# GDN head loop: per-token key norm moved from a TensorE column sum to a ScalarE square-accumulate over the transposed keys

A Trainium2 kernel in raw Bass, reviewed for correctness before it was run.

## The reference

~~~python
import math
import jax, jax.numpy as jnp
from jax import lax
import numpy as np
D_MODEL = 1024
BATCH = 1
SEQ = 512
DEPTH = 1
MEM_LEN = 256
EPS = 1e-6
CONV_K = 4
GDN_HEADS = 8
GDN_DK = 128
GDN_DV = 128
GDN_DIM = GDN_HEADS * GDN_DV
GDN_CHUNK = 64
GDN_COLS = 4 * GDN_DIM + 2 * GDN_HEADS
SSM_DIM = D_MODEL
SSM_HEADDIM = 64
SSM_HEADS = SSM_DIM // SSM_HEADDIM
SSM_GROUPS = 2
SSM_HPG = SSM_HEADS // SSM_GROUPS
SSM_STATE = 128
SSM_CHUNK = 128
SSM_BC = SSM_GROUPS * SSM_STATE
SSM_COLS = 2 * SSM_DIM + 2 * SSM_BC + SSM_HEADS
MIX_DIM = GDN_DIM + SSM_DIM
IN_COLS = GDN_COLS + SSM_COLS
MEM_HEADS = 4
MEM_HEADDIM = D_MODEL // MEM_HEADS
D_FF = 4 * D_MODEL
kernel_name = "hybrid_gdn_ssd_parallel_heads_memxattn"
def rmsnorm(x, w):
    xf = x.astype(jnp.float32)
    y = xf * lax.rsqrt(jnp.mean(xf * xf, axis=-1, keepdims=True) + EPS)
    return (y * w.astype(jnp.float32)).astype(x.dtype)
def l2norm(x):
    return x * lax.rsqrt(jnp.sum(x * x, axis=-1, keepdims=True) + EPS)
def causal_depthwise_conv(x, w, b=None):
    K, C = w.shape
    xp = jnp.pad(x, ((0, 0), (K - 1, 0), (0, 0)))
    y = lax.conv_general_dilated(xp, w[:, None, :].astype(x.dtype), window_strides=(1,),
                                 padding='VALID', dimension_numbers=('NWC', 'WIO', 'NWC'),
                                 feature_group_count=C)
    if b is not None:
        y = y + b.astype(x.dtype)
    return y
def gated_delta_rule_chunked(q, k, v, g, beta):
    Bsz, T, H, Dk = q.shape
    Dv = v.shape[-1]
    C = GDN_CHUNK
    N = T // C
    q = l2norm(q) * (Dk ** -0.5)
    k = l2norm(k)
    def chunks(t):
        return t.reshape(Bsz, N, C, H, -1).transpose(0, 3, 1, 2, 4)
    q, k, v = chunks(q), chunks(k), chunks(v)
    g = g.reshape(Bsz, N, C, H).transpose(0, 3, 1, 2)
    beta = beta.reshape(Bsz, N, C, H).transpose(0, 3, 1, 2)
    g_cs = jnp.cumsum(g, axis=-1)
    causal = jnp.tril(jnp.ones((C, C), dtype=bool))
    strict = jnp.tril(jnp.ones((C, C), dtype=bool), -1)
    decay = jnp.exp(jnp.where(causal, g_cs[..., :, None] - g_cs[..., None, :], -jnp.inf))
    k_beta = k * beta[..., None]
    v_beta = v * beta[..., None]
    Lmat = jnp.where(strict, jnp.einsum('bhncd,bhnsd->bhncs', k_beta, k) * decay, 0.0)
    Amat = Lmat + jnp.eye(C, dtype=jnp.float32)
    rhs = jnp.concatenate([v_beta, k_beta * jnp.exp(g_cs)[..., None]], axis=-1)
    sol = lax.linalg.triangular_solve(Amat, rhs, left_side=True, lower=True, unit_diagonal=True)
    u = sol[..., :Dv]
    w = sol[..., Dv:]
    attn_intra = jnp.einsum('bhncd,bhnsd->bhncs', q, k) * decay
    q_dec = q * jnp.exp(g_cs)[..., None]
    k_dec = k * jnp.exp(g_cs[..., -1:] - g_cs)[..., None]
    chunk_decay = jnp.exp(g_cs[..., -1])
    def step(S, inp):
        qd, kd, u_c, w_c, a_c, cd = inp
        v_new = u_c - jnp.einsum('bhcd,bhde->bhce', w_c, S)
        o = jnp.einsum('bhcd,bhde->bhce', qd, S) + jnp.einsum('bhcs,bhse->bhce', a_c, v_new)
        S = S * cd[..., None, None] + jnp.einsum('bhcd,bhce->bhde', kd, v_new)
        return S, o
    mv = lambda t: jnp.moveaxis(t, 2, 0)
    S0 = jnp.zeros((Bsz, H, Dk, Dv), jnp.float32)
    _, o = lax.scan(step, S0, (mv(q_dec), mv(k_dec), mv(u), mv(w), mv(attn_intra), mv(chunk_decay)))
    return o.transpose(1, 0, 3, 2, 4).reshape(Bsz, T, H, Dv)
def gdn_mixer(p, conv_w, a_log, dt_bias, norm_w):
    Bsz, T, _ = p.shape
    qkv = jax.nn.silu(causal_depthwise_conv(p[..., :3 * GDN_DIM], conv_w))
    z = p[..., 3 * GDN_DIM:4 * GDN_DIM]
    b_raw = p[..., 4 * GDN_DIM:4 * GDN_DIM + GDN_HEADS].astype(jnp.float32)
    a_raw = p[..., 4 * GDN_DIM + GDN_HEADS:].astype(jnp.float32)
    qkv = qkv.astype(jnp.float32)
    q = qkv[..., :GDN_DIM].reshape(Bsz, T, GDN_HEADS, GDN_DK)
    k = qkv[..., GDN_DIM:2 * GDN_DIM].reshape(Bsz, T, GDN_HEADS, GDN_DK)
    v = qkv[..., 2 * GDN_DIM:].reshape(Bsz, T, GDN_HEADS, GDN_DV)
    beta = jax.nn.sigmoid(b_raw)
    g = -jnp.exp(a_log.astype(jnp.float32)) * jax.nn.softplus(a_raw + dt_bias.astype(jnp.float32))
    o = gated_delta_rule_chunked(q, k, v, g, beta)
    zf = z.astype(jnp.float32).reshape(Bsz, T, GDN_HEADS, GDN_DV)
    o = rmsnorm(o, norm_w) * jax.nn.silu(zf)
    return o.reshape(Bsz, T, GDN_DIM).astype(p.dtype)
def ssd_chunked(x, dt, A, Bm, Cm):
    Bsz, T, H, P = x.shape
    L = SSD_L = SSM_CHUNK
    Nc = T // L
    G, J, N = SSM_GROUPS, SSM_HPG, SSM_STATE
    xdt = (x * dt[..., None]).reshape(Bsz, Nc, L, G, J, P)
    a = (dt * A).reshape(Bsz, Nc, L, H).transpose(0, 3, 1, 2)
    Bc = Bm.reshape(Bsz, Nc, L, G, N)
    Cc = Cm.reshape(Bsz, Nc, L, G, N)
    a_cs = jnp.cumsum(a, axis=-1)
    causal = jnp.tril(jnp.ones((L, L), dtype=bool))
    seg = jnp.exp(jnp.where(causal, a_cs[..., :, None] - a_cs[..., None, :], -jnp.inf))
    CB = jnp.einsum('bclgn,bcsgn->bgcls', Cc, Bc)
    scores = seg.reshape(Bsz, G, J, Nc, L, L) * CB[:, :, None]
    y_diag = jnp.einsum('bgjcls,bcsgjp->bclgjp', scores, xdt)
    decay_states = jnp.exp(a_cs[..., -1:] - a_cs).reshape(Bsz, G, J, Nc, L)
    states = jnp.einsum('bclgn,bgjcl,bclgjp->bcgjpn', Bc, decay_states, xdt)
    chunk_decay = jnp.exp(a_cs[..., -1]).reshape(Bsz, G, J, Nc)
    def step(h, inp):
        st, dec = inp
        return h * dec[..., None, None] + st, h
    h0 = jnp.zeros((Bsz, G, J, P, N), jnp.float32)
    _, prev = lax.scan(step, h0, (jnp.moveaxis(states, 1, 0), jnp.moveaxis(chunk_decay, 3, 0)))
    prev = jnp.moveaxis(prev, 0, 1)
    y_off = jnp.einsum('bclgn,bcgjpn,bgjcl->bclgjp', Cc, prev,
                       jnp.exp(a_cs).reshape(Bsz, G, J, Nc, L))
    return (y_diag + y_off).reshape(Bsz, T, H, P)
def ssd_mixer(p, conv_w, conv_b, a_log, dt_bias, d_skip, norm_w):
    Bsz, T, _ = p.shape
    z = p[..., :SSM_DIM]
    xbc = jax.nn.silu(causal_depthwise_conv(p[..., SSM_DIM:2 * SSM_DIM + 2 * SSM_BC], conv_w, conv_b))
    dt_raw = p[..., 2 * SSM_DIM + 2 * SSM_BC:].astype(jnp.float32)
    xbc = xbc.astype(jnp.float32)
    xs = xbc[..., :SSM_DIM].reshape(Bsz, T, SSM_HEADS, SSM_HEADDIM)
    Bm = xbc[..., SSM_DIM:SSM_DIM + SSM_BC].reshape(Bsz, T, SSM_GROUPS, SSM_STATE)
    Cm = xbc[..., SSM_DIM + SSM_BC:].reshape(Bsz, T, SSM_GROUPS, SSM_STATE)
    dt = jax.nn.softplus(dt_raw + dt_bias.astype(jnp.float32))
    A = -jnp.exp(a_log.astype(jnp.float32))
    y = ssd_chunked(xs, dt, A, Bm, Cm) + xs * d_skip.astype(jnp.float32)[:, None]
    yg = (y.reshape(Bsz, T, SSM_DIM) * jax.nn.silu(z.astype(jnp.float32)))
    yg = yg.reshape(Bsz, T, SSM_GROUPS, SSM_DIM // SSM_GROUPS)
    yg = yg * lax.rsqrt(jnp.mean(yg * yg, axis=-1, keepdims=True) + EPS)
    yg = yg.reshape(Bsz, T, SSM_DIM) * norm_w.astype(jnp.float32)
    return yg.astype(p.dtype)
def memory_cross_attention(h, m, wq, wk, wv, wo):
    Bsz, T, _ = h.shape
    M = m.shape[1]
    q = (h @ wq).reshape(Bsz, T, MEM_HEADS, MEM_HEADDIM)
    k = (m @ wk).reshape(Bsz, M, MEM_HEADS, MEM_HEADDIM)
    v = (m @ wv).reshape(Bsz, M, MEM_HEADS, MEM_HEADDIM)
    s = jnp.einsum('bthd,bmhd->bhtm', q, k).astype(jnp.float32) * (MEM_HEADDIM ** -0.5)
    pr = jax.nn.softmax(s, axis=-1).astype(v.dtype)
    o = jnp.einsum('bhtm,bmhd->bthd', pr, v).reshape(Bsz, T, D_MODEL)
    return o @ wo
def _inv_softplus_dt(key, n):
    dt = jnp.exp(jax.random.uniform(key, (n,), minval=math.log(1e-3), maxval=math.log(1e-1)))
    return dt + jnp.log(-jnp.expm1(-dt))
def setup_inputs(seed: int = 0) -> dict:
    key = jax.random.key(seed)
    ks = jax.random.split(key, 26)
    nrm = lambda k, shape, s: jax.random.normal(k, shape, jnp.float32) * s
    gain = lambda k, n: 1.0 + 0.02 * jax.random.normal(k, (n,), jnp.float32)
    return {
        "x": nrm(ks[0], (BATCH, SEQ, D_MODEL), 1.0),
        "mem": nrm(ks[1], (BATCH, MEM_LEN, D_MODEL), 1.0),
        "norm1_w": gain(ks[2], D_MODEL),
        "w_in": nrm(ks[3], (D_MODEL, IN_COLS), D_MODEL ** -0.5),
        "gdn_conv_w": nrm(ks[4], (CONV_K, 3 * GDN_DIM), CONV_K ** -0.5),
        "gdn_a_log": jnp.log(jax.random.uniform(ks[5], (GDN_HEADS,), minval=1.0, maxval=16.0)),
        "gdn_dt_bias": _inv_softplus_dt(ks[6], GDN_HEADS),
        "gdn_norm_w": gain(ks[7], GDN_DV),
        "ssm_conv_w": nrm(ks[8], (CONV_K, SSM_DIM + 2 * SSM_BC), CONV_K ** -0.5),
        "ssm_conv_b": nrm(ks[9], (SSM_DIM + 2 * SSM_BC,), 0.02),
        "ssm_a_log": jnp.log(jax.random.uniform(ks[10], (SSM_HEADS,), minval=1.0, maxval=16.0)),
        "ssm_dt_bias": _inv_softplus_dt(ks[11], SSM_HEADS),
        "ssm_d": gain(ks[12], SSM_HEADS),
        "ssm_norm_w": gain(ks[13], SSM_DIM),
        "w_out": nrm(ks[14], (MIX_DIM, D_MODEL), MIX_DIM ** -0.5),
        "norm2_w": gain(ks[15], D_MODEL),
        "mem_norm_w": gain(ks[16], D_MODEL),
        "wq_mem": nrm(ks[17], (D_MODEL, D_MODEL), D_MODEL ** -0.5),
        "wk_mem": nrm(ks[18], (D_MODEL, D_MODEL), D_MODEL ** -0.5),
        "wv_mem": nrm(ks[19], (D_MODEL, D_MODEL), D_MODEL ** -0.5),
        "wo_mem": nrm(ks[20], (D_MODEL, D_MODEL), D_MODEL ** -0.5),
        "norm3_w": gain(ks[21], D_MODEL),
        "w_up": nrm(ks[22], (D_MODEL, D_FF), D_MODEL ** -0.5),
        "w_down": nrm(ks[23], (D_FF, D_MODEL), D_FF ** -0.5),
        "final_norm_w": gain(ks[24], D_MODEL),
    }
def reference(x, mem, norm1_w, w_in, gdn_conv_w, gdn_a_log, gdn_dt_bias, gdn_norm_w,
              ssm_conv_w, ssm_conv_b, ssm_a_log, ssm_dt_bias, ssm_d, ssm_norm_w, w_out,
              norm2_w, mem_norm_w, wq_mem, wk_mem, wv_mem, wo_mem, norm3_w, w_up, w_down,
              final_norm_w):
    m = rmsnorm(mem, mem_norm_w)
    for _ in range(DEPTH):
        h = rmsnorm(x, norm1_w)
        p = h @ w_in
        o_a = gdn_mixer(p[..., :GDN_COLS], gdn_conv_w, gdn_a_log, gdn_dt_bias, gdn_norm_w)
        o_b = ssd_mixer(p[..., GDN_COLS:], ssm_conv_w, ssm_conv_b, ssm_a_log, ssm_dt_bias,
                        ssm_d, ssm_norm_w)
        x = x + jnp.concatenate([o_a, o_b], axis=-1) @ w_out
        x = x + memory_cross_attention(rmsnorm(x, norm2_w), m, wq_mem, wk_mem, wv_mem, wo_mem)
        u = jax.nn.relu(rmsnorm(x, norm3_w) @ w_up)
        x = x + (u * u) @ w_down
    return rmsnorm(x, final_norm_w)
_drawn_inputs = setup_inputs
def setup_inputs(seed=0):
    import zlib
    import numpy as np
    out = dict(_drawn_inputs(seed))
    spreads = {}
    factors = {'gdn_norm_w': 8.0,
     'ssm_conv_b': 3.402,
     'ssm_d': 7.774,
     'ssm_norm_w': 4.547,
     'norm2_w': 8.0,
     'mem_norm_w': 8.0,
     'norm3_w': 9.615,
     'final_norm_w': 8.214}
    for name, (base, spread) in spreads.items():
        noise = np.random.default_rng([zlib.crc32(name.encode()), seed]).standard_normal(out[name].shape)
        drawn = base * np.exp(spread * noise) if base else spread * noise
        out[name] = __import__('jax').numpy.asarray(drawn.astype(out[name].dtype))
    for name, factor in factors.items():
        out[name] = (out[name] * factor).astype(out[name].dtype)
    return out
~~~

## The kernel before

This version passed the check below.

Parts that the change does not touch are left out, as marked.

~~~python
from contextlib import ExitStack
import concourse.bass as bass
import numpy as np
from concourse import mybir
F32 = mybir.dt.float32
F32R = mybir.dt.float32r
BF16 = mybir.dt.bfloat16
ALU = mybir.AluOpType
ACT = mybir.ActivationFunctionType
AX = mybir.AxisListType
P = 128
D = 1024
T = 512
M = 256
KT = D // P
TT = T // P
MT = M // P
HALF = 512
EPS = 1e-6
TAPS = 4
HG = 8
GDN = HG * P
GDN_COLS = 4 * GDN + 2 * HG
HS = 16
HP = 64
XT = D // P
GROUPS = 2
BC = GROUPS * P
HEADS = HG + HS
MIX = (GDN + D) // P
FF = 4 * D
FT = FF // P
AH = 4
HD = D // AH
LEVELS = 7
SLOTS = 4
RAW_SLOTS = 2
SLAB = 1024
S_GDN = 0
S_BC = S_GDN + 4 * HG
S_XZ = S_BC + 4
S_OUT = S_XZ + 2 * XT
S_MEM = S_OUT + MIX
S_WO = S_MEM + 3 * KT
S_UP = S_WO + KT
S_DOWN = S_UP + FT
S_END = S_DOWN + FT
MEM_ORDER = ([("k", 0), ("k", 1), ("k", 2), ("k", 3), ("q", 0), ("k", 4), ("k", 5), ("q", 1), ("k", 6), ("k", 7)]
             + [("v", 0), ("v", 1), ("v", 2), ("q", 2), ("v", 3), ("v", 4), ("v", 5), ("q", 3), ("v", 6), ("v", 7)]
             + [("q", 4), ("q", 5), ("q", 6), ("q", 7)])
MEM_FIRST = 20
MEM_FILL = [[20], [21], [22, 23], []]
def mem_made(pos):
    return sum(w != "v" for w, _ in MEM_ORDER[:pos])
C_ID, C_TRI, C_ONES, C_VEC, C_MASK = 0, 1, 2, 3, 4
NCONST = C_MASK + LEVELS
V_CB, V_NW, V_GN, VROWS = 0, 12, 20, 21
G_G, G_NEG, G_NEXP, G_DEC, G_CD, G_BETA, KINDS = 0, 1, 2, 3, 4, 5, 6
NORM_TILES = 4 * TT + MT
# ... lines 60 to 79 left out
def layer(nc, a, out):
    with ExitStack() as ctx:
        def sb(name, shape, dt=F32):
            return ctx.enter_context(nc.sbuf_tensor(name, shape, dt))
        def sem(name):
            return ctx.enter_context(nc.semaphore(name))
        B = [ctx.enter_context(nc.psum_tensor(f"bank{i}", [P, HALF], F32)) for i in range(8)]
# ... lines 87 to 94 left out
        x0 = x0_scope.enter_context(nc.sbuf_tensor("x0", [P, TT, D], F32))
# ... lines 96 to 100 left out
        gT_hi = gT_scope.enter_context(nc.sbuf_tensor("gT_hi", [HEADS, T], F32R))
        gT_lo = gT_scope.enter_context(nc.sbuf_tensor("gT_lo", [HEADS, T], F32R))
# ... lines 103 to 106 left out
        def mb(name, shape, dt=F32, where=ctx):
            return where.enter_context(nc.sbuf_tensor(name, shape, dt))
# ... lines 109 to 114 left out
        dcol = mb("dcol", [P, XT], where=inner)
        gates = mb("gates", [P, HEADS, KINDS, TT], where=inner)
        cacc = mb("cacc", [P, 2, T], where=inner)
        bcA = mb("bcA", [P, 4, T], where=inner)
        gdn = ExitStack()
        qA = mb("qA", [P, T], where=gdn)
        kA = mb("kA", [P, T], where=gdn)
        vA = mb("vA", [P, T], where=gdn)
        cwB = mb("cwB", [P, 2, 12], where=gdn)
        colB = mb("colB", [P, 2, KINDS, TT], where=gdn)
        selB = mb("selB", [HEADS, 2], F32R, gdn)
        br2B = mb("br2B", [P, 2, 2, TT], where=gdn)
        ssA = mb("ssA", [P, 3, TT], where=gdn)
        sqW = mb("sqW", [P, T], where=gdn)
        start = ExitStack()
        rows_g = mb("rows_g", [96, P], where=start)
        rows_s = mb("rows_s", [48, P], where=start)
        rows_v = mb("rows_v", [VROWS, P], where=start)
        wsm = mb("wsm", [P, KT, 32], where=start)
        wsm_hi = mb("wsm_hi", [P, KT, 32], F32R, start)
        wsm_lo = mb("wsm_lo", [P, KT, 32], F32R, start)
        brow = mb("brow", [P, HEADS], where=start)
        arow = mb("arow", [P, HEADS], where=start)
        graw = mb("graw", [32, T], where=start)
        gr = mb("gr", [P, TT, 32], where=start)
# ... lines 140 to 193 left out
        a_hi = mb("a_hi", [P, 4, T], F32R)
        a_lo = mb("a_lo", [P, 4, T], F32R)
        sq_out = mb("sq_out", [P, HALF])
        sm = mb("sm", [P, 2, 4, TT])
        names = """
        par_in cst_in n_row mem_in xr_in out_done
        slab_hi slab_ready slab_used
        n_sq n_add n_mean n_root n_rstd n_xn n_tr n_hi n_lo
        rows_tr rows_cp wsm_hi_ok wsm_lo_ok gate_mm gate_cp gate_raw gate_dve gate_act gate_cs gates_ok
        gT_tr gT_hi_ok gT_lo_ok
        d_cols d_cw d_sse d_rec d_br d_nb d_kb d_qd d_kd d_u d_at d_v d_off d_n1 d_m d_inv d_r d_s d_o2q d_oz d_fe d_fr mix_done
        d_tap a_tap a_silu z_done
        pe_ss pe_g pe_gm pe_kk pe_kq pe_kt pe_vt pe_mt pe_x pe_n pe_ks pe_v pe_s pe_o pe_f pe_fb
        a_eg a_dt a_q2 a_rinv a_x a_m a_v a_o2 a_k2 a_rf
        as_tap ds_tap as_silu zs_done pb_tr pb_cb ab_tok db_cb
        ds_cw ds_cols ds_bcur ds_xdt ds_xdd ds_cd ds_sc ds_h ds_y1 ds_mix
        ps_g ps_m ps_x ps_st ps_y as_eg as_dt as_sq ds_sq
        gn_sum gn_mean gn_root gn_rec
        cut_hi cut_lo row_done x_add kq_ok vm_ok
        at_s at_max at_neg at_exp at_rec at_pn at_tr at_prt at_pv at_o
        up_relu up_sq fin_y
        """.split()
        S = {n: sem(n) for n in names}
        x_in = [sem(f"x_in{t}") for t in range(TT)]
        raw_in = [sem(f"raw_in{j}") for j in range(RAW_SLOTS)]
        block = ctx.enter_context(nc.Block())
# ... lines 220 to 229 left out
        def _(sp):
            w_in_v = a["w_in"].rearrange("(k p) n -> p k n", p=P)
            def slab(s, j, src):
# ... lines 233 to 236 left out
                sp.dma_start(dst, src).then_inc(raw_in[j % RAW_SLOTS], 16)
            def cols(w, c0):
                return w[:, :, bass.ds(c0, P)]
            def rows(w, r0):
# ... lines 241 to 320 left out
        def _(pe):
# ... lines 322 to 389 left out
            def gate_sums():
                pe.wait_ge(S["gate_cs"], 1)
                gsrc = gt[:, 5].rearrange("p c h -> p (c h)")
                mm(B[7][:, P:P + TT * HEADS], tri, gsrc, start=True, stop=True)
                mm(B[7][:, 2 * P:2 * P + TT * HEADS], ones, gsrc, start=True, stop=True).then_inc(S["gate_mm"], 1)
            for x in range(32):
                if x == 4:
# ... lines 397 to 412 left out
            def gdn_iter(h, a_, b, par, dense, inv, chain):
# ... lines 414 to 429 left out
                            if k == 0:
                                if j == 0:
                                    pe.wait_ge(S["d_tap"], 9 * HG)
                                elif j == 1:
                                    pe.wait_ge(S["z_done"], HG)
                                else:
                                    pe.wait_ge(S["ds_tap"], 3 * (j - 1))
                            dense_k(S_BC + j, j, B[j % 2], k)
                        else:
                            if k == 0:
                                pe.wait_ge(S["ds_tap"], 3 * (3 + j))
                            dense_k(S_XZ + j, j, B[j], k)
                def ss():
                    pe.wait_ge(S["a_k2"], a_ + 1)
                    need(pe, S["mix_done"], a_ - 1)
                    for c in range(TT):
                        m = mm(B[5][:, c:c + 1], chunk(sqW, c), ones[:, 0:1], start=True, stop=True)
                    m.then_inc(S["pe_ss"], 1)
                def gsum():
                    pe.wait_ge(S["d_cols"], a_ + 1)
                    need(pe, S["d_v"], a_)
                    if isinstance(a_, int) and a_ == 0:
                        pe.wait_ge(S["gT_hi_ok"], 1)
                        pe.wait_ge(S["gT_lo_ok"], 1)
                    sel = selB[:, pa:pa + 1].to_broadcast([HEADS, P])
                    mm(B[7][:], sel, gT_hi[:], start=True, stop=False, skip_group_check=True)
                    mm(B[7][:], sel, gT_lo[:], start=False, stop=False, skip_group_check=True).then_inc(S["pe_g"], 1)
                def mask():
                    pe.wait_ge(S["a_eg"], a_ + 1)
                    mm(B[7][:], negm[:, 0, :], negm[:, 1:, :].rearrange("p c t -> p (c t)"), start=False,
                       stop=True, skip_group_check=True).then_inc(S["pe_gm"], 1)
                def kk():
                    need(pe, S["a_x"], 6 * a_)
                    pe.wait_ge(S["a_silu"], 3 * a_ + 2)
                    for c in range(TT):
                        m = mm(chunk(B[2], c), chunk(kA, c), chunk(kA, c), start=True, stop=True)
                    m.then_inc(S["pe_kk"], 1)
                def kq():
                    need(pe, S["d_m"], 6 * a_)
                    for c in range(TT):
                        m = mm(chunk(B[3], c), chunk(kA, c), chunk(qA, c), start=True, stop=True)
                    m.then_inc(S["pe_kq"], 1)
                def kt():
                    need(pe, S["d_inv"], a_)
                    for c in range(TT):
                        m = nc.tensor.transpose(chunk(B[4], c), chunk(kA, c), ident)
                    m.then_inc(S["pe_kt"], 1)
                def vt():
                    pe.wait_ge(S["a_dt"], a_ + 1)
                    pe.wait_ge(S["a_silu"], 3 * a_ + 3)
                    for c in range(TT):
                        m = nc.tensor.transpose(chunk(B[7], c), chunk(vA, c), ident)
                    m.then_inc(S["pe_vt"], 1)
                def mt(l):
                    if l == 0:
                        pe.wait_ge(S["d_n1"], a_ + 1)
                        pe.wait_ge(S["d_kd"], a_ + 1)
                    else:
                        pe.wait_ge(S["d_m"], 6 * a_ + l)
                        pe.wait_ge(S["a_m"], 6 * a_ + l)
                    for c in range(TT):
                        m = nc.tensor.transpose(chunk(B[4], c), chunk(nW if l == 0 else mW, c), ident)
                    m.then_inc(S["pe_mt"], 1)
                def xm(l):
                    pe.wait_ge(S["d_off"], 7 * a_ + l + 1)
                    if l == 1:
                        pe.wait_ge(S["a_m"], 6 * a_ + 1)
                        pe.wait_ge(S["d_u"], a_ + 1)
                    else:
                        pe.wait_ge(S["d_m"], 6 * a_ + l - 1)
                        pe.wait_ge(S["a_x"], 6 * a_ + l - 1)
                    for c in range(TT):
                        m = mm(B[2][:, c * HP:(c + 1) * HP], chunk(u_off[:, l % 2, :], c), even_blocks(chunk(mW, c), l),
                               start=True, stop=True)
                    m.then_inc(S["pe_x"], 1)
                def nn(l):
                    pe.wait_ge(S["a_x"], 6 * a_ + l)
                    if l == 1:
                        pe.wait_ge(S["d_at"], a_ + 1)
                    else:
                        pe.wait_ge(S["a_m"], 6 * a_ + l)
                        pe.wait_ge(S["d_m"], 6 * a_ + l - 1)
                    for c in range(TT):
                        half = slice(c * HP, (c + 1) * HP)
                        m = mm(B[3][:, half], chunk(nW, c), xW[:, half], start=True, stop=True)
                    m.then_inc(S["pe_n"], 1)
                def ks(c):
                    pe.wait_ge(S["d_s"], 3 * b + c)
                    mm(B[5][:, 0:P], chunk(kB[:, pb, :], c), stS[:], start=True, stop=True).then_inc(S["pe_ks"], 1)
                def vv(c):
                    if c == 0:
                        pe.wait_ge(S["d_inv"], b + 1)
                        pe.wait_ge(S["d_v"], b + 1)
                        if inv:
                            pe.wait_ge(S["d_sse"], a_ + 1)
                        else:
                            need(pe, S["mix_done"], b)
                        rhs = chunk(vB[:, pb, :], 0)
                    else:
                        pe.wait_ge(S["d_r"], 3 * b + c)
                        rhs = rR[:]
                    mm(B[5][:, 0:P], chunk(nB[:, pb, :], c), rhs, start=True, stop=True).then_inc(S["pe_v"], 1)
                def oo(c):
                    if c == 0:
                        need(pe, S["d_oz"], b)
                        pe.wait_ge(S["d_at"], b + 1)
                    else:
                        mm(chunk(B[6], c), stS[:], chunk(qdB[:, pb, :], c), start=True, stop=False)
                    pe.wait_ge(S["a_v"], 4 * b + c + 1)
                    m = mm(chunk(B[6], c), vN[:], chunk(atB[:, pb, :], c), start=(c == 0), stop=True)
                    if c < TT - 1:
                        mm(B[5][:, 0:P], chunk(kdB[:, pb, :], c), vN[:], start=True, stop=True).then_inc(S["pe_s"], 1)
                    else:
                        m.then_inc(S["pe_o"], 1)
                def fsum():
                    pe.wait_ge(S["d_o2q"], b + 1)
                    for c in range(TT):
                        m = mm(B[5][:, c:c + 1], chunk(sqW, c), cst[:, C_VEC, 0:1], start=True, stop=True)
                    m.then_inc(S["pe_f"], 1)
                def fb():
                    pe.wait_ge(S["d_fr"], b + 1)
                    for c in range(TT):
                        m = mm(chunk(B[5], c), fW[:, 2, c:c + 1].to_broadcast([P, P]), ident, start=True, stop=True)
                    m.then_inc(S["pe_fb"], 1)
                def b_tr():
                    pe.wait_ge(S["a_x"], 6 * HG)
                    pe.wait_ge(S["d_m"], 6 * HG)
                    pe.wait_ge(S["as_silu"], 2)
# ... lines 558 to 560 left out
                        m.then_inc(S["pb_tr"], 1)
                def cb_mm():
                    pe.wait_ge(S["d_inv"], HG)
                    pe.wait_ge(S["ab_tok"], 1)
                    pe.wait_ge(S["as_silu"], 4)
                    for g in range(GROUPS):
                        for c in range(TT):
                            m = mm(chunk(B[4 - 2 * g], c), chunk(bcA[:, g, :], c), chunk(bcA[:, 2 + g, :], c), start=True, stop=True)
                        m.then_inc(S["pb_cb"], 1)
                I = lambda f, *x: f(*x) if inv else None
                C = lambda f, *x: f(*x) if chain else None
                E = lambda f: f() if dense == "xz" else None
                I(ss); I(gsum); I(kk); D(1)
                I(kq); I(kt); C(vv, 0); E(b_tr); D(1)
                I(mask); C(oo, 0); D(1)
                C(ks, 1); D(2)
                I(vt); C(vv, 1); D(2)
                I(mt, 0); C(oo, 1); D(1)
                I(xm, 1); C(ks, 2); D(2)
                I(nn, 1); C(vv, 2); D(1)
                I(xm, 2); I(mt, 1); C(oo, 2); D(2)
                I(nn, 2); C(ks, 3); E(cb_mm); D(2)
                I(xm, 3); I(mt, 2); C(vv, 3); D(2)
                I(nn, 3); C(oo, 3); D(2)
                I(xm, 4); I(mt, 3); D(2)
                I(nn, 4); C(fsum); D(2)
# ... lines 587 to 599 left out
            def ssd_iter(j, i, par, dense, ssd_):
                pi = 1 - par
                steps = iter(range(16))
                def D(n):
                    if not dense:
                        return
                    for _ in range(n):
# ... lines 607 to 612 left out
                        dense_k(S_XZ + 2 * j + u, (2 * par + u), B[u], k)
                def gsum(hh):
                    bank = B[7] if hh == 0 else B[2]
                    if hh == 0:
# ... lines 617 to 809 left out
        def _(act):
            A = nc.scalar.activation
            def norm_sq(batch, i, src, dump):
                g = batch[1] + i
                for f in range(2):
                    need(act, S["n_sq"], 2 * g + f)
                    A(dump, src[:, f * HALF:(f + 1) * HALF], ACT.Square,
                      accum_out=stat[:, f, g:g + 1]).then_inc(S["n_sq"], 1)
            def norm_root(batch, i):
                g = batch[1] + i
# ... lines 820 to 890 left out
            def gdn_iter(h, a_, b, par, dense, inv, chain):
                pa, pb = 1 - par, par
                def eg_():
                    act.wait_ge(S["pe_g"], a_ + 1)
                    need(act, S["d_qd"], a_)
                    A(eg[:], B[7][:], ACT.Exp).then_inc(S["a_eg"], 1)
                def dt():
                    act.wait_ge(S["pe_gm"], a_ + 1)
                    act.wait_ge(S["d_cols"], a_ + 1)
                    need(act, S["d_u"], a_)
                    need(act, S["d_at"], a_)
                    for c in range(TT):
                        m = A(chunk(dt_, c), chunk(B[7], c), ACT.Exp, bias=colB[:, pa, G_NEG, c:c + 1])
                    m.then_inc(S["a_dt"], 1)
                def q2():
                    act.wait_ge(S["a_silu"], 3 * a_ + 1)
                    need(act, S["d_o2q"], a_ - 1)
                    A(q_sqB[:, pa, :], qA[:], ACT.Square, scale=float(np.sqrt(EPS) * P)).then_inc(S["a_q2"], 1)
                def rinv():
                    act.wait_ge(S["d_sse"], a_ + 1)
                    need(act, S["d_v"], a_)
                    A(ssA[:, 1, :], ssA[:, 0, :], ACT.Sqrt).then_inc(S["a_rinv"], 1)
                def v(c):
                    act.wait_ge(S["pe_v"], 4 * b + c + 1)
                    A(vN[:], B[5][:, 0:P], ACT.Copy, scale=br2B[:, pb, 0, c:c + 1]).then_inc(S["a_v"], 1)
                def m_(l):
                    act.wait_ge(S["pe_mt"], 7 * a_ + l + 1)
                    A((nW if l else mW)[:], B[4][:], ACT.Copy).then_inc(S["a_m"], 1)
                def x_(l):
                    act.wait_ge(S["pe_x"], 6 * a_ + l)
                    A(xW[:], B[2][:, 0:TT * HP], ACT.Copy).then_inc(S["a_x"], 1)
                def o2():
                    act.wait_ge(S["pe_o"], b + 1)
                    A(sqW[:], B[6][:], ACT.Square).then_inc(S["a_o2"], 1)
                def rf():
                    act.wait_ge(S["d_fe"], b + 1)
                    A(fW[:, 1, :], fW[:, 0, :], ACT.Sqrt).then_inc(S["a_rf"], 1)
                def tap(t):
                    act.wait_ge(S["slab_used"], 4 * h + t + 1)
                    act.wait_ge(S["d_cw"], h + 1)
                    need(act, S["a_silu"], 3 * h + t - 1)
                    A(cacc[:, t % 2, :], B[t % 2][:], ACT.Copy, scale=cwB[:, par, 9 + t:10 + t]).then_inc(S["a_tap"], 1)
                def silu(t):
                    act.wait_ge(S["d_tap"], 9 * h + 3 * t + 3)
                    if inv:
                        act.wait_ge(S[("pe_kq", "pe_kt", "pe_vt")[t]], a_ + 1)
                        if t < 2:
                            act.wait_ge(S[("d_qd", "d_kb")[t]], a_ + 1)
                        if t == 0:
                            act.wait_ge(S["a_q2"], a_ + 1)
                    A((qA, kA, vA)[t][:], cacc[:, t % 2, :], ACT.Silu).then_inc(S["a_silu"], 1)
                def k2():
                    act.wait_ge(S["a_silu"], 3 * h + 2)
                    if chain:
                        act.wait_ge(S["pe_f"], b + 1)
                    if inv:
                        act.wait_ge(S["pe_ss"], a_ + 1)
                    A(sqW[:], kA[:], ACT.Square).then_inc(S["a_k2"], 1)
                def z():
                    act.wait_ge(S["slab_used"], 4 * h + 4)
                    A(mix[:, bass.ds(h, 1), :].rearrange("p o t -> p (o t)"), B[1][:], ACT.Silu).then_inc(S["z_done"], 1)
                I = lambda f, *x: f(*x) if inv else None
                C = lambda f, *x: f(*x) if chain else None
                H = lambda f, *x: f(*x) if dense == "head" else None
                def tap_(t):
                    if dense == "head":
                        tap(t)
                    elif dense == "bc":
                        conv_tap(t)
                def silu_(t):
                    if dense == "head":
                        silu(t)
                    elif dense == "bc":
                        bc_silu(t)
                def W(j):
                    if dense == "head":
                        w_cut(S_GDN // 4 + h + 1, j)
                    elif dense == "bc":
                        w_cut(S_XZ // 4, j)
                I(eg_); C(v, 0); I(dt); I(q2); I(rinv)
                if dense == "xz":
                    conv_tap(3)
                    w_cut(S_XZ // 4, 3)
                C(v, 1); I(m_, 0)
                if dense == "xz":
                    bc_silu(3)
                    b_copy()
                I(x_, 1); C(v, 2); tap_(0)
                if not inv and not chain:
                    gate_exp()
                I(x_, 2); I(m_, 1); W(0)
                I(x_, 3); I(m_, 2); C(v, 3); tap_(1); C(o2)
                if dense == "xz":
                    x0_tap()
                I(x_, 4); I(m_, 3); W(1); C(rf); silu_(0)
                I(x_, 5); I(m_, 4); silu_(1); H(k2)
                if not inv and not chain:
                    act.wait_ge(S["gT_tr"], 1)
                    A(gT_hi[:], B[7][0:HEADS, :], ACT.Copy).then_inc(S["gT_hi_ok"], 1)
                tap_(2); W(2)
                I(x_, 6); I(m_, 5); silu_(2); H(z)
                if dense == "head":
                    W(3)
            def b_copy():
                act.wait_ge(S["d_qd"], HG)
                act.wait_ge(S["d_kb"], HG)
                for g in range(GROUPS):
                    act.wait_ge(S["pb_tr"], g + 1)
# ... lines 999 to 1018 left out
            gdn_iter(None, None, HG - 1, 1, "xz", False, True)
            act.wait_ge(S["mix_done"], HG)
            def out_hi(i, j):
                k = 4 * i + j
                tile_hi(S_OUT, i, j, lambda k: mix[:, k, :], None if k < HG else vec[:, V_NW + k - HG:V_NW + k - HG + 1])
            def ssd_iter(j, i, par, dense, ssd_, ring=None):
                pi = 1 - par
                def eg_(hh):
                    act.wait_ge(S["ps_g"], 2 * i + hh + 1)
                    need(act, S["ps_y"], i)
                    A(egS[:, hh, :], (B[7], B[2])[hh][:], ACT.Exp).then_inc(S["as_eg"], 1)
                def dt(hh):
                    act.wait_ge(S["ps_m"], 2 * i + hh + 1)
                    act.wait_ge(S["ds_cols"], i + 1)
# ... lines 1033 to 1050 left out
                def square(k):
                    act.wait_ge(S["ds_mix"], k + 1)
                    need(act, S["ds_sq"], k + 1)
                    A(y_sq, mix[:, bass.ds(HG + k, 1), :].rearrange("p o t -> p (o t)"), ACT.Square).then_inc(S["as_sq"], 1)
                if ssd_ and dense:
                    eg_(0); eg_(1); dt(0); dt(1)
# ... lines 1057 to 1097 left out
            for hd in range(AH):
# ... lines 1099 to 1101 left out
                for t in range(TT):
                    A(pr[:, hd % 2, t, :], B[2 + t // 2][:, (t % 2) * M:(t % 2 + 1) * M], ACT.Exp,
                      bias=sm[:, hd % 2, 1, t:t + 1], scale=float(HD) ** -0.5,
                      accum_out=sm[:, hd % 2, 2, t:t + 1]).then_inc(S["at_exp"], 1)
                if hd == 0:
                    values_out()
# ... lines 1108 to 1148 left out
        def _(dve):
            V = nc.vector
# ... lines 1151 to 1186 left out
            def add_residual(seg, s_end, t, scale=None):
# ... lines 1188 to 1191 left out
                for f in range(2):
                    x = x_res[:, t, f * HALF:(f + 1) * HALF]
                    need(dve, S["x_add"], 8 * (seg - 1) + 2 * t + f + 1)
                    if scale is None:
                        TTn(x, x, B[2 * t + f][:], ALU.add).then_inc(S["x_add"], 1)
                    else:
                        V.scalar_tensor_tensor(out=x, in0=B[2 * t + f][:], scalar=scale, in1=x,
                                               op0=ALU.mult, op1=ALU.add).then_inc(S["x_add"], 1)
            def product_norm(batch, seg, s_end, scale=lambda t: None):
                for i in range(TT):
# ... lines 1202 to 1265 left out
            def tap(acc, bank, w, sem_, n0, d):
                if d > 1:
                    dve.wait_ge(sem_, n0 + d - 1)
                V.scalar_tensor_tensor(out=acc[:, d:], in0=bank[:, 0:T - d], scalar=w(TAPS - 1 - d), in1=acc[:, d:],
                                       op0=ALU.mult, op1=ALU.add).then_inc(sem_, 1)
            def gdn_iter(h, a_, b, par, dense, inv, chain):
                pa, pb = 1 - par, par
                def cw():
                    V.tensor_copy(cwB[:, par, :], cw_g[:].rearrange("p (x h) -> p x h", h=HG)[:, :, bass.ds(h, 1)]
                                  .rearrange("p x o -> p (x o)")).then_inc(S["d_cw"], 1)
                def cols():
                    V.tensor_copy(selB[:, pa:pa + 1], cst[0:HEADS, C_ID, bass.ds(a_, 1)])
                    V.tensor_copy(colB[:, pa, :, :].rearrange("p k c -> p (k c)"),
                                  gates[:, bass.ds(a_, 1), :, :].rearrange("p o k c -> p (o k c)")).then_inc(S["d_cols"], 1)
                def ss():
                    dve.wait_ge(S["pe_ss"], a_ + 1)
                    need(dve, S["a_rinv"], a_)
                    V.tensor_scalar(ssA[:, 0, :], B[5][:, 0:TT], EPS, None, ALU.add).then_inc(S["d_sse"], 1)
                    dve.wait_ge(S["d_sse"], a_ + 1)
                    V.reciprocal(ssA[:, 2, :], ssA[:, 0, :]).then_inc(S["d_rec"], 1)
                    dve.wait_ge(S["d_rec"], a_ + 1)
                    dve.wait_ge(S["d_cols"], a_ + 1)
                    need(dve, S["a_v"], 4 * (a_ - 1))
                    TTn(br2B[:, pa, 0, :], ssA[:, 2, :], colB[:, pa, G_BETA, :], ALU.mult).then_inc(S["d_br"], 1)
                    dve.wait_ge(S["d_br"], a_ + 1)
                    V.tensor_scalar(br2B[:, pa, 1, :], br2B[:, pa, 0, :], -1.0, None, ALU.mult).then_inc(S["d_nb"], 1)
                def kb():
                    dve.wait_ge(S["a_silu"], 3 * a_ + 2)
                    need(dve, S["pe_o"], a_ - 1)
                    V.tensor_copy(kB[:, pa, :], kA[:]).then_inc(S["d_kb"], 1)
                def qd():
                    dve.wait_ge(S["a_eg"], a_ + 1)
                    TTn(qdB[:, pa, :], qA[:], eg[:], ALU.mult).then_inc(S["d_qd"], 1)
                def kd():
                    dve.wait_ge(S["pe_kt"], a_ + 1)
                    TTn(kdB[:, pa, :].rearrange("p (c d) -> p c d", c=TT), B[4][:].rearrange("p (c d) -> p c d", c=TT),
                        bcast(colB[:, pa, G_DEC, :], P), ALU.mult).then_inc(S["d_kd"], 1)
                def u():
                    dve.wait_ge(S["pe_kk"], a_ + 1)
                    dve.wait_ge(S["a_dt"], a_ + 1)
                    dve.wait_ge(S["d_nb"], a_ + 1)
                    for c in range(TT):
                        m = V.scalar_tensor_tensor(out=chunk(u_neg, c), in0=chunk(B[2], c), scalar=br2B[:, pa, 1, c:c + 1],
                                                   in1=chunk(dt_, c), op0=ALU.mult, op1=ALU.mult)
                    m.then_inc(S["d_u"], 1)
                def off(l):
                    dve.wait_ge(S["d_u"], a_ + 1)
                    need(dve, S["pe_x"], 6 * a_ + max(l - 2, 0))
# ... lines 1314 to 1317 left out
                def n1():
                    dve.wait_ge(S["d_off"], 7 * a_ + 1)
                    need(dve, S["pe_n"], 6 * a_)
                    TTn(nW[:].rearrange("p (c t) -> p c t", c=TT), u_off[:, 0, :].rearrange("p (c t) -> p c t", c=TT),
                        ident.unsqueeze(1).to_broadcast([P, TT, P]), ALU.add).then_inc(S["d_n1"], 1)
                def at():
                    dve.wait_ge(S["pe_kq"], a_ + 1)
                    TTn(atB[:, pa, :], B[3][:], dt_[:], ALU.mult).then_inc(S["d_at"], 1)
                def vb():
                    dve.wait_ge(S["pe_vt"], a_ + 1)
                    dve.wait_ge(S["a_rinv"], a_ + 1)
                    TTn(vB[:, pa, :].rearrange("p (c d) -> p c d", c=TT), B[7][:].rearrange("p (c d) -> p c d", c=TT),
                        bcast(ssA[:, 1, :], P), ALU.mult).then_inc(S["d_v"], 1)
                def m_(l):
                    dve.wait_ge(S["pe_n"], 6 * a_ + l)
                    if l == 1:
                        dve.wait_ge(S["a_m"], 6 * a_ + 1)
                    else:
                        dve.wait_ge(S["d_m"], 6 * a_ + l - 1)
                    even = even_blocks(mW[:], l)
                    TTn(even, even, B[3][:, 0:TT * HP].rearrange("p (b w) -> p b w", w=1 << l), ALU.add).then_inc(S["d_m"], 1)
                def inverse():
                    dve.wait_ge(S["pe_mt"], 7 * a_ + 7)
                    V.tensor_copy(nB[:, pa, :], B[4][:]).then_inc(S["d_inv"], 1)
                def r(c):
                    dve.wait_ge(S["pe_ks"], 3 * b + c)
                    V.scalar_tensor_tensor(out=rR[:], in0=B[5][:, 0:P], scalar=colB[:, pb, G_NEXP, c:c + 1],
                                           in1=chunk(vB[:, pb, :], c), op0=ALU.mult, op1=ALU.add).then_inc(S["d_r"], 1)
                def s(c):
                    dve.wait_ge(S["pe_s"], 3 * b + c + 1)
                    if c == 0:
                        V.tensor_copy(stS[:], B[5][:, 0:P]).then_inc(S["d_s"], 1)
                    else:
                        dve.wait_ge(S["d_s"], 3 * b + c)
                        V.scalar_tensor_tensor(out=stS[:], in0=stS[:], scalar=colB[:, pb, G_CD, c:c + 1], in1=B[5][:, 0:P],
                                               op0=ALU.mult, op1=ALU.add).then_inc(S["d_s"], 1)
                def mixb():
                    return mix[:, bass.ds(b, 1), :].rearrange("p o t -> p (o t)")
                def o2q():
                    dve.wait_ge(S["a_o2"], b + 1)
                    dve.wait_ge(S["a_q2"], b + 1)
                    TTn(sqW[:], sqW[:], q_sqB[:, pb, :], ALU.add).then_inc(S["d_o2q"], 1)
                def oz_():
                    dve.wait_ge(S["a_o2"], b + 1)
                    dve.wait_ge(S["z_done"], b + 1)
                    need(dve, S["mix_done"], b)
                    V.scalar_tensor_tensor(out=oz[:], in0=B[6][:], scalar=vec[:, V_GN:V_GN + 1], in1=mixb(),
                                           op0=ALU.mult, op1=ALU.mult).then_inc(S["d_oz"], 1)
                def fe():
                    dve.wait_ge(S["pe_f"], b + 1)
                    V.tensor_scalar(fW[:, 0, :], B[5][:, 0:TT], EPS * EPS * P, None, ALU.add).then_inc(S["d_fe"], 1)
                def fr():
                    dve.wait_ge(S["a_rf"], b + 1)
                    V.reciprocal(fW[:, 2, :], fW[:, 1, :]).then_inc(S["d_fr"], 1)
                def mx_():
                    dve.wait_ge(S["pe_fb"], b + 1)
                    dve.wait_ge(S["d_oz"], b + 1)
                    TTn(mixb(), oz[:], B[5][:], ALU.mult).then_inc(S["mix_done"], 1)
                def conv(t, d):
                    if dense == "head":
                        if d == 1:
                            dve.wait_ge(S["a_tap"], 3 * h + t + 1)
                        tap(cacc[:, t % 2, :], B[t % 2], lambda x: cwB[:, par, 3 * x + t:3 * x + t + 1], S["d_tap"], 9 * h + 3 * t, d)
                    elif dense == "bc":
                        if d == 1:
                            dve.wait_ge(S["as_tap"], t + 1)
                        tap(cacc[:, t % 2, :], B[t % 2], lambda x: cw_s[:, 12 * x + 8 + t:12 * x + 9 + t], S["ds_tap"], 3 * t, d)
                I = lambda f, *x: f(*x) if inv else None
                C = lambda f, *x: f(*x) if chain else None
                H = lambda f, *x: f(*x) if dense == "head" else None
                I(cols); H(cw); I(ss); I(kb); I(qd); I(kd)
                C(s, 0); C(r, 1)
                if dense == "xz":
                    dve.wait_ge(S["as_tap"], 4)
                    for d in range(1, TAPS):
                        tap(cacc[:, 1, :], B[1], lambda x: cw_s[:, 12 * x + 11:12 * x + 12], S["ds_tap"], 9, d)
                I(u); I(off, 0); I(n1); I(at); C(s, 1); I(off, 1)
                I(vb); C(r, 2); I(off, 2); I(m_, 1)
                conv(0, 1); C(s, 2); I(off, 3); I(m_, 2)
                conv(0, 2); C(r, 3); conv(0, 3)
                if not inv and not chain:
                    gate_tail()
                    for i in range(MT):
# ... lines 1401 to 1426 left out
            def square_sum(k):
                dve.wait_ge(S["as_sq"], k + 1)
                acc = gsq[:, bass.ds(k // 4, 1), :].rearrange("p o t -> p (o t)")
                dve.wait_ge(S["ds_sq"], k + 1)
                TTn(acc, acc, y_sq, ALU.add).then_inc(S["ds_sq"], 1)
            def out_lo(i, j):
                k = 4 * i + j
                tile_lo(0, i, j, lambda k: mix[:, k, :], None if k < HG else vec[:, V_NW + k - HG:V_NW + k - HG + 1])
            def ssd_iter(j, i, par, dense, ssd_):
# ... lines 1436 to 1481 left out
                if ssd_:
# ... lines 1483 to 1493 left out
                    V.scalar_tensor_tensor(out=y1, in0=xA[:, pi, :], scalar=cwS[:, pi, 5:6], in1=B[6][:],
                                           op0=ALU.mult, op1=ALU.add).then_inc(S["ds_y1"], 1)
                    dve.wait_ge(S["ds_y1"], i + 1)
                    dve.wait_ge(S["zs_done"], i + 1)
# ... lines 1498 to 1574 left out
PAR_DMAS = 14
N_SLABS = S_END
INPUTS = ["x", "mem", "norm1_w", "w_in", "gdn_conv_w", "gdn_a_log", "gdn_dt_bias", "gdn_norm_w", "ssm_conv_w",
          "ssm_conv_b", "ssm_a_log", "ssm_dt_bias", "ssm_d", "ssm_norm_w", "w_out", "norm2_w", "mem_norm_w",
          "wq_mem", "wk_mem", "wv_mem", "wo_mem", "norm3_w", "w_up", "w_down", "final_norm_w"]
def kernel(**inputs):
# ... lines 1581 to 1588 left out
    for name, arr in host.items():
        arrays[f"in_{name}"] = arr
        aps[name] = nc.dram_tensor(f"in_{name}", arr.shape, mybir.dt.from_np(arr.dtype), kind="ExternalInput").ap()
    out = nc.dram_tensor("out_0", (1, T, D), F32, kind="ExternalOutput").ap()
# ... lines 1593 to 1596 left out
~~~

## The change

The sum of squares of each key vector is now taken from the transposed keys that `kt` already places in bank 4. ScalarE squares each 128-column chunk with `accum_out` into a new row of `ssA`. This removes the square of `kA` into `sqW`, the four one-column matmuls into bank 5, and their two semaphores. The transpose now comes ahead of the key-query product, and VectorE's key copy comes ahead of the norm work, so that the new chain starts early.

~~~diff
--- before.py
+++ after.py
@@ -123,9 +123,10 @@
         cwB = mb("cwB", [P, 2, 12], where=gdn)
         colB = mb("colB", [P, 2, KINDS, TT], where=gdn)
         selB = mb("selB", [HEADS, 2], F32R, gdn)
         br2B = mb("br2B", [P, 2, 2, TT], where=gdn)
-        ssA = mb("ssA", [P, 3, TT], where=gdn)
+        ssA = mb("ssA", [P, 4, TT], where=gdn)
+        k_sq = mb("k_sq", [P, P], where=gdn)
         sqW = mb("sqW", [P, T], where=gdn)
         start = ExitStack()
         rows_g = mb("rows_g", [96, P], where=start)
         rows_s = mb("rows_s", [48, P], where=start)
@@ -202,10 +203,10 @@
         rows_tr rows_cp wsm_hi_ok wsm_lo_ok gate_mm gate_cp gate_raw gate_dve gate_act gate_cs gates_ok
         gT_tr gT_hi_ok gT_lo_ok
         d_cols d_cw d_sse d_rec d_br d_nb d_kb d_qd d_kd d_u d_at d_v d_off d_n1 d_m d_inv d_r d_s d_o2q d_oz d_fe d_fr mix_done
         d_tap a_tap a_silu z_done
-        pe_ss pe_g pe_gm pe_kk pe_kq pe_kt pe_vt pe_mt pe_x pe_n pe_ks pe_v pe_s pe_o pe_f pe_fb
-        a_eg a_dt a_q2 a_rinv a_x a_m a_v a_o2 a_k2 a_rf
+        pe_g pe_gm pe_kk pe_kq pe_kt pe_vt pe_mt pe_x pe_n pe_ks pe_v pe_s pe_o pe_f pe_fb
+        a_eg a_dt a_q2 a_rinv a_x a_m a_v a_o2 a_ss a_rf
         as_tap ds_tap as_silu zs_done pb_tr pb_cb ab_tok db_cb
         ds_cw ds_cols ds_bcur ds_xdt ds_xdd ds_cd ds_sc ds_h ds_y1 ds_mix
         ps_g ps_m ps_x ps_st ps_y as_eg as_dt as_sq ds_sq
         gn_sum gn_mean gn_root gn_rec
@@ -438,14 +439,8 @@
                         else:
                             if k == 0:
                                 pe.wait_ge(S["ds_tap"], 3 * (3 + j))
                             dense_k(S_XZ + j, j, B[j], k)
-                def ss():
-                    pe.wait_ge(S["a_k2"], a_ + 1)
-                    need(pe, S["mix_done"], a_ - 1)
-                    for c in range(TT):
-                        m = mm(B[5][:, c:c + 1], chunk(sqW, c), ones[:, 0:1], start=True, stop=True)
-                    m.then_inc(S["pe_ss"], 1)
                 def gsum():
                     pe.wait_ge(S["d_cols"], a_ + 1)
                     need(pe, S["d_v"], a_)
                     if isinstance(a_, int) and a_ == 0:
@@ -519,12 +514,9 @@
                 def vv(c):
                     if c == 0:
                         pe.wait_ge(S["d_inv"], b + 1)
                         pe.wait_ge(S["d_v"], b + 1)
-                        if inv:
-                            pe.wait_ge(S["d_sse"], a_ + 1)
-                        else:
-                            need(pe, S["mix_done"], b)
+                        need(pe, S["mix_done"], b)
                         rhs = chunk(vB[:, pb, :], 0)
                     else:
                         pe.wait_ge(S["d_r"], 3 * b + c)
                         rhs = rR[:]
@@ -569,10 +561,10 @@
                         m.then_inc(S["pb_cb"], 1)
                 I = lambda f, *x: f(*x) if inv else None
                 C = lambda f, *x: f(*x) if chain else None
                 E = lambda f: f() if dense == "xz" else None
-                I(ss); I(gsum); I(kk); D(1)
-                I(kq); I(kt); C(vv, 0); E(b_tr); D(1)
+                I(gsum); I(kk); D(1)
+                I(kt); I(kq); C(vv, 0); E(b_tr); D(1)
                 I(mask); C(oo, 0); D(1)
                 C(ks, 1); D(2)
                 I(vt); C(vv, 1); D(2)
                 I(mt, 0); C(oo, 1); D(1)
@@ -918,10 +910,17 @@
                     A((nW if l else mW)[:], B[4][:], ACT.Copy).then_inc(S["a_m"], 1)
                 def x_(l):
                     act.wait_ge(S["pe_x"], 6 * a_ + l)
                     A(xW[:], B[2][:, 0:TT * HP], ACT.Copy).then_inc(S["a_x"], 1)
+                def ss():
+                    act.wait_ge(S["pe_kt"], a_ + 1)
+                    need(act, S["d_sse"], a_)
+                    for c in range(TT):
+                        need(act, S["a_ss"], 4 * a_ + c)
+                        A(k_sq[:], chunk(B[4], c), ACT.Square, accum_out=ssA[:, 3, c:c + 1]).then_inc(S["a_ss"], 1)
                 def o2():
                     act.wait_ge(S["pe_o"], b + 1)
+                    need(act, S["pe_f"], b)
                     A(sqW[:], B[6][:], ACT.Square).then_inc(S["a_o2"], 1)
                 def rf():
                     act.wait_ge(S["d_fe"], b + 1)
                     A(fW[:, 1, :], fW[:, 0, :], ACT.Sqrt).then_inc(S["a_rf"], 1)
@@ -938,15 +937,8 @@
                             act.wait_ge(S[("d_qd", "d_kb")[t]], a_ + 1)
                         if t == 0:
                             act.wait_ge(S["a_q2"], a_ + 1)
                     A((qA, kA, vA)[t][:], cacc[:, t % 2, :], ACT.Silu).then_inc(S["a_silu"], 1)
-                def k2():
-                    act.wait_ge(S["a_silu"], 3 * h + 2)
-                    if chain:
-                        act.wait_ge(S["pe_f"], b + 1)
-                    if inv:
-                        act.wait_ge(S["pe_ss"], a_ + 1)
-                    A(sqW[:], kA[:], ACT.Square).then_inc(S["a_k2"], 1)
                 def z():
                     act.wait_ge(S["slab_used"], 4 * h + 4)
                     A(mix[:, bass.ds(h, 1), :].rearrange("p o t -> p (o t)"), B[1][:], ACT.Silu).then_inc(S["z_done"], 1)
                 I = lambda f, *x: f(*x) if inv else None
@@ -966,9 +958,9 @@
                     if dense == "head":
                         w_cut(S_GDN // 4 + h + 1, j)
                     elif dense == "bc":
                         w_cut(S_XZ // 4, j)
-                I(eg_); C(v, 0); I(dt); I(q2); I(rinv)
+                I(eg_); I(ss); C(v, 0); I(dt); I(q2); I(rinv)
                 if dense == "xz":
                     conv_tap(3)
                     w_cut(S_XZ // 4, 3)
                 C(v, 1); I(m_, 0)
@@ -982,9 +974,9 @@
                 I(x_, 3); I(m_, 2); C(v, 3); tap_(1); C(o2)
                 if dense == "xz":
                     x0_tap()
                 I(x_, 4); I(m_, 3); W(1); C(rf); silu_(0)
-                I(x_, 5); I(m_, 4); silu_(1); H(k2)
+                I(x_, 5); I(m_, 4); silu_(1)
                 if not inv and not chain:
                     act.wait_ge(S["gT_tr"], 1)
                     A(gT_hi[:], B[7][0:HEADS, :], ACT.Copy).then_inc(S["gT_hi_ok"], 1)
                 tap_(2); W(2)
@@ -1277,11 +1269,11 @@
                     V.tensor_copy(selB[:, pa:pa + 1], cst[0:HEADS, C_ID, bass.ds(a_, 1)])
                     V.tensor_copy(colB[:, pa, :, :].rearrange("p k c -> p (k c)"),
                                   gates[:, bass.ds(a_, 1), :, :].rearrange("p o k c -> p (o k c)")).then_inc(S["d_cols"], 1)
                 def ss():
-                    dve.wait_ge(S["pe_ss"], a_ + 1)
+                    dve.wait_ge(S["a_ss"], 4 * a_ + 4)
                     need(dve, S["a_rinv"], a_)
-                    V.tensor_scalar(ssA[:, 0, :], B[5][:, 0:TT], EPS, None, ALU.add).then_inc(S["d_sse"], 1)
+                    V.tensor_scalar(ssA[:, 0, :], ssA[:, 3, :], EPS, None, ALU.add).then_inc(S["d_sse"], 1)
                     dve.wait_ge(S["d_sse"], a_ + 1)
                     V.reciprocal(ssA[:, 2, :], ssA[:, 0, :]).then_inc(S["d_rec"], 1)
                     dve.wait_ge(S["d_rec"], a_ + 1)
                     dve.wait_ge(S["d_cols"], a_ + 1)
@@ -1297,8 +1289,9 @@
                     dve.wait_ge(S["a_eg"], a_ + 1)
                     TTn(qdB[:, pa, :], qA[:], eg[:], ALU.mult).then_inc(S["d_qd"], 1)
                 def kd():
                     dve.wait_ge(S["pe_kt"], a_ + 1)
+                    dve.wait_ge(S["a_ss"], 4 * a_ + 4)
                     TTn(kdB[:, pa, :].rearrange("p (c d) -> p c d", c=TT), B[4][:].rearrange("p (c d) -> p c d", c=TT),
                         bcast(colB[:, pa, G_DEC, :], P), ALU.mult).then_inc(S["d_kd"], 1)
                 def u():
                     dve.wait_ge(S["pe_kk"], a_ + 1)
@@ -1384,9 +1377,9 @@
                         tap(cacc[:, t % 2, :], B[t % 2], lambda x: cw_s[:, 12 * x + 8 + t:12 * x + 9 + t], S["ds_tap"], 3 * t, d)
                 I = lambda f, *x: f(*x) if inv else None
                 C = lambda f, *x: f(*x) if chain else None
                 H = lambda f, *x: f(*x) if dense == "head" else None
-                I(cols); H(cw); I(ss); I(kb); I(qd); I(kd)
+                I(cols); H(cw); I(kb); I(ss); I(kd); I(qd)
                 C(s, 0); C(r, 1)
                 if dense == "xz":
                     dve.wait_ge(S["as_tap"], 4)
                     for d in range(1, TAPS):
~~~

## The check

The check is the build for the chip, then a run in the instruction-level simulator with its race detector on. The run must end, and the outputs must be finite and agree with the reference within bounds. The ways it can end:

A. it passes
B. a data race: two accesses to the same memory (SBUF, PSUM or DRAM) that nothing orders, a PSUM bank conflict among them
C. a semaphore race: a wait that different increments can meet, or an increment or clear that is not ordered with a wait and can change what the wait sees
D. deadlock or hang: instructions wait on each other for ever, whether the build finds the cycle, the simulator stops, or the run times out
E. NaN or inf turns up in an output or on the way
F. wrong values: finite, but they differ from the reference by more than the check allows
G. a read of memory that was never written or still holds another tile's data, or an access out of bounds
H. the build refuses the kernel: no space, an operand or instruction that the hardware rules do not allow, or a check of the builder such as low-precision accumulation
I. the chip stops the program with an error

## The review, before the run

**Bank 4.** `kt` writes it behind `need(pe, S["d_inv"], a_)`. ScalarE `ss` reads it behind `pe_kt >= a_+1`. VectorE `kd` reads it behind the new `dve.wait_ge(S["a_ss"], 4 * a_ + 4)`, so the two readers cannot meet in the bank. The next writer, `mt(0)`, waits on `d_kd >= a_+1`, which follows all four ScalarE reads. Closed.

**`kA` after the swap of `kt` and `kq`.** This place deserves the least trust. `silu(1)` overwrites `kA` and waits on `pe_kt`, but `kq` now reads `kA` after `kt`, so that wait no longer covers it. The cover is on ScalarE itself. `silu_(0)` always precedes `silu_(1)` in its stream and waits on `pe_kq >= a_+1`. `kk` is earlier on TensorE, and the VectorE reader is held by `d_kb`. In the "bc" pass `silu_` becomes `bc_silu`, and `b_copy` waits on later TensorE work (`pb_tr`). Closed.

**`ssA` row 3 and `k_sq`.** ScalarE rewrites row 3 behind `need(act, S["d_sse"], a_)`, that is, after the previous head's VectorE read. Each square waits for `4 * a_ + c`, so both `k_sq` and the accumulator column are ordered within a head and across heads. All four columns are written before `ss` reads them. Row 0 is still guarded by `a_rinv`.

**Counts.** `a_ss` rises by 4 per head, reaching 32 over eight heads. For head 0 the self-waits are 0 (nothing to wait for), 1, 2 and 3, and VectorE waits for 4. For head 7 they are 28 to 31, then 32. One engine increments it and nothing clears it. No `pe_ss` or `a_k2` remains in the visible code.

**`sqW`.** Only `o2`, `o2q` and `fsum` use it now. `o2` for head b waits on `pe_f >= b`, meaning `fsum(b-1)` is done; that `fsum` waited on `d_o2q >= b`. Closed.

**Bank 5.** `vv(0)` now always has `need(pe, S["mix_done"], b)`. The removed `ss` waited for `a_-1`, which is the same number because `b = a_-1`. The last reader of the previous head is `mx_`, which increments `mix_done`. Later uses within the head keep their `a_v`, `d_s`, `d_r` and `d_fr` waits.

**VectorE reorder.** `kb` no longer sits behind a TensorE wait from `ss`. `need(dve, S["pe_o"], a_ - 1)` still covers the last `ks` read of the same-parity `kB`. `d_kd` no longer implies `d_qd`. The readers of `qdB` come an iteration later, behind `d_at` and `d_inv`, which both follow `qd`. `eg_` waits on `d_qd` directly.

**Deadlock.** TensorE reaches `kt` needing only `d_cols`, the first VectorE work of the trip, and results of the previous trip. One dense step also stands before `kt`, as before. ScalarE needs `pe_g`, then `pe_kt`. VectorE needs `a_ss`, then releases `rinv`. `v(0)` and `dt` already depended on TensorE passing `kt`, so the new ScalarE wait closes no cycle. The first inverse head has no chain. The "xz" pass has no inverse, so it skips `ss`.

**Values.** `kA` is [d, token]; its transpose is [token, d]. The free-axis sum of squares therefore has the same [token, chunk] layout as the old column of bank 5, and EPS is added in the same place. Square with `accum_out` is already used in `norm_sq`.

**Space.** `k_sq` adds 512 bytes per partition and `ssA` 16. Much of the allocation is not shown. Later scopes that reuse the `gdn` region may overlap different tensors after the shift. `act.wait_ge(S["mix_done"], HG)` orders ScalarE at the hand-over, and tensors before `ssA` do not move. This is a residual risk, not a traced fault.

Chances: A 86%, B 5%, C 1%, D 2%, E 0.5%, F 1.5%, G 1%, H 2.5%, I 0.5%.

Forecast: A

## The result

The version passed the check.

## Which parts matter

Each of these was run through the same check:

- the change without its part at lines 442 to 526 (from `def ss():`) of the kernel before: passed the check
- the change without its part at lines 942 to 970 (from `def k2():`) of the kernel before: deadlocked ("DeadlockException: Deadlock detected! / simulate(): machine quiescent with 11 timeline(s) still parked — deadlock: /   core 0 I-445: parked on SemWait { wait: SyncWait { sync_type: semaphore, id: 106, ant_name: Some("slab_hi"), wait_mode: sem_ge_reg, wait_value: None, wait_reg: Some("Pool_tmp_442") }, receive_overhead_ns: 35 }")

## Why

**Bank 4, the riskiest place.** The transposed keys in bank 4 now have two readers on different engines. The Trainium skill, page "PSUM — Partial Sum Buffer", says two engines on one bank and quadrant at once collide, read against read included.

TensorE fills the bank in `kt`. ScalarE `ss` reads it after `act.wait_ge(S["pe_kt"], a_ + 1)`. VectorE `kd` reads it after `dve.wait_ge(S["a_ss"], 4 * a_ + 4)`. The next writer, `mt(0)`, waits on `d_kd`.

In this stream the wait in `kd` is a second cover. The order `I(kb); I(ss); I(kd)` puts VectorE's `ss` first, and `ss` waits for the same count. One slip that would break it is moving `kd` ahead of `ss` and also dropping its own wait (not run).

**Count of `a_ss`.** ScalarE raises it four times per head. The self-wait `need(act, S["a_ss"], 4 * a_ + c)` orders the rewrites of `k_sq`, and VectorE waits for all four. For head 0 it waits for 4, and for head 7 for 32.

The second run with a part left out shows that the call and the wait belong together. That part holds `def k2():` and the line that gains `I(ss);`, so ScalarE's `ss` stays defined but is never called. The waiter is early in VectorE's trip, at `dve.wait_ge(S["a_ss"], 4 * a_ + 4)`. The only increment is `.then_inc(S["a_ss"], 1)` inside the uncalled function, so nothing can meet the wait.

VectorE then never raises `d_sse`. On ScalarE, `rinv` comes later in the trip's first line, after `eg_`, `dt` and `q2`, and waits on `d_sse`. The `W` cuts come after `rinv` in the same stream. That fits the printed report, a timeline parked on `slab_hi`. The link from `a_ss` to the `W` cuts is read from the code. That `w_cut` raises `slab_hi` is inferred, since its body is among the lines left out; the message names one parked timeline and not `a_ss`.

**`kA` after the swap of `kt` and `kq`.** `silu(1)` overwrites `kA` and waits on `pe_kt`, which no longer implies that `kq` has read `kA`. `silu_(0)` stands earlier in ScalarE's stream and waits on `pe_kq`. There is a second cover: `dt`, earlier still in the trip, waits on `pe_gm`, which TensorE raises in `mask` after `kq`. Moving `silu_(1)` just ahead of `silu_(0)` would lose the first cover and keep the second (not run).

**Bank 5.** `vv(0)` is the head's first writer there, now behind `need(pe, S["mix_done"], b)`. The first run with a part left out keeps the old `d_sse` wait for trips with `inv`, and it passed. The unused `def ss():` it also keeps does nothing, because its call is gone.

So in trips with `inv` either wait was enough for this check. The call of `mx_` is in the lines left out; if it stands in the previous trip, VectorE's own order puts it before the `d_sse` increment. Removing both waits was not run.

**`sqW`.** `o2`, `o2q` and `fsum` are its only visible users now. `need(act, S["pe_f"], b)` puts the write for head b after `fsum` of head b-1. Dropping that line was not run. By the code, `rf` of the previous trip stands earlier in ScalarE's stream and waits on `d_fe`, which `fe` raises after `pe_f`, so the line looks like a second cover.

**`qd` after `kd`.** `oo(c)` for c above 0 reads `qdB` in the following trip. `oo(0)` comes first and waits on `d_at`, which VectorE raises after `qd`.

**No cycle.** TensorE reaches `kt` on `d_cols` and on results of the previous trip, with one dense step before it, as in the old order. Within the trip, what ScalarE's `eg_` and `ss` wait for from other engines is TensorE's `pe_g` and `pe_kt`. `vv(0)` already stood behind `kt`, so putting `ss` ahead of `v(0)` adds no backward edge.

**Values and space.** The free-axis sum over a transposed chunk gives the same [token, chunk] layout as the old column in bank 5. The pass settles the bound and the allocation. It does not say which single waits are needed, nor whether the version is faster.

## On a chip

The pass leaves open whether a run on the chip is free of `PSUM_COLLISION` in bank 4, where ScalarE and VectorE now both read the transposed keys; the waits on `a_ss` are meant to keep them apart. The danger rests on the Trainium skill, page "PSUM — Partial Sum Buffer", and the protection on the code; no chip run is shown.

## The review in hindsight

The forecast was right. A sound step was to follow the swap of `kt` and `kq` to `kA`: the review saw that `pe_kt` no longer covers `kq`, and closed it with "The cover is on ScalarE itself", through the `pe_kq` wait in `silu_(0)`. The count of `a_ss`, 4 per head up to 32, also held.

Three statements were less sharp than the code allows. For `kA` against `kq` the review names the wait in `silu_(0)`, but the `pe_gm` wait in `dt` covers it too. For bank 4 the review credits "the new" wait in `kd`, but VectorE's `ss` comes before `kd` and already waits for the same count, so that line is a second cover. For bank 5 it rests on `mix_done`, which is enough. The run that kept the `d_sse` wait also passed, so `mix_done` is not the only wait that would do. The space doubt was fairly marked as residual, and the pass closed it.

## What to carry to other kernels

When a reduction moves to another engine, check that the new producer is called in every trip whose consumer waits on its semaphore; a function that is defined but not called leaves the wait unmet, and the run that lost the call deadlocked. When two producers swap places, list every wait that used the later one to vouch for the earlier, and find what covers the earlier one now. When a second engine starts to read a PSUM bank, order it against the existing reader too, because two reads can collide.
